# A change to a kernel

A Trainium2 kernel in raw Bass. Each change is traced through the code before it is run; then its result is given, and at the end why.

## The inputs

From the reference program:

~~~python
D_MODEL = 1024
BATCH = 1
SEQ = 256
DEPTH = 2
DEC_BATCH = 8
DEC_SEQ = 4
PAST_LEN = 256
PAGE_SIZE = 128
N_HEADS = 8
HEAD_DIM = D_MODEL // N_HEADS
IDX_HEADS = 8
IDX_DIM = 64
IDX_TOPK = 256
IDX_QBLOCK = 64
ATTN_SCALE = HEAD_DIM ** -0.5
ATTN_SPLITS = (N_HEADS * HEAD_DIM,
               2 * N_HEADS * HEAD_DIM,
               3 * N_HEADS * HEAD_DIM,
               3 * N_HEADS * HEAD_DIM + IDX_HEADS * IDX_DIM,
               3 * N_HEADS * HEAD_DIM + IDX_HEADS * IDX_DIM + IDX_DIM)
ATTN_IN = 3 * N_HEADS * HEAD_DIM + IDX_HEADS * IDX_DIM + IDX_DIM + IDX_HEADS
GM_CHUNK = 128
GM_WIDTH = D_MODEL
GM_GROUPS = 8
GM_GROUP_DIM = GM_WIDTH // GM_GROUPS
D_FF = 2816
N_EXPERTS = 8
TOP_K_EXPERTS = 2
D_FF_EXPERT = 3584
N_ATTN_LAYERS = (DEPTH + 1) // 2
N_GMLP_LAYERS = DEPTH // 2
EPS = 1e-6
NEG = -1e30
kernel_name = 'dsa_gmlp_hybrid_step'
~~~

The reference program's inputs, by name, type and shape:

~~~text
x_prompt: float32 [1, 256, 1024]
x_sample: float32 [8, 4, 1024]
cache_k: float32 [1, 20, 128, 8, 128]
cache_v: float32 [1, 20, 128, 8, 128]
cache_kidx: float32 [1, 20, 128, 64]
page_table: int32 [8, 2]
norm_mix: float32 [2, 1024]
norm_ffn: float32 [2, 1024]
attn_w_in: float32 [1, 1024, 3656]
attn_g_q: float32 [1, 128]
attn_g_k: float32 [1, 128]
attn_g_kidx: float32 [1, 64]
attn_w_out: float32 [1, 1024, 1024]
gm_w_in: float32 [1, 1024, 2048]
gm_ln_g: float32 [1, 1024]
gm_ln_b: float32 [1, 1024]
gm_w_s: float32 [1, 8, 128, 128]
gm_b_s: float32 [1, 8, 128]
gm_w_out: float32 [1, 1024, 1024]
ffn_w_gate: float32 [1, 1024, 2816]
ffn_w_up: float32 [1, 1024, 2816]
ffn_w_down: float32 [1, 2816, 1024]
moe_w_router: float32 [1, 1024, 8]
moe_w_gate: float32 [1, 8, 1024, 3584]
moe_w_up: float32 [1, 8, 1024, 3584]
moe_w_down: float32 [1, 8, 3584, 1024]
~~~

## The kernel

This version passes the check below. Parts that the changes do not touch are left out, as marked.

~~~python
import itertools
from contextlib import ExitStack
import concourse.bass as bass
from concourse import mybir
from concourse.alu_op_type import AluOpType as ALU
F32 = mybir.dt.float32
F32R = mybir.dt.float32r
I32 = mybir.dt.int32
ACT = mybir.ActivationFunctionType
AX = mybir.AxisListType
P = 128
D = 1024
KD = D // P
NP = 256
NSEQ, TS = 8, 4
NS = NSEQ * TS
T = NP + NS
ROWS = [P, P, NS]
H, HD = 8, 128
IH, ID = 8, 64
PAST = 256
PAGES = PAST // P
# ... lines 23 to 27 left out
CH = 512
# ... lines 29 to 31 left out
EPS = 1e-6
NEG = -1e30
MARK = -3e38
MARKED = -2e38
SCALE = HD ** -0.5
# ... lines 37 to 42 stand in the diff
WD = 3
GATE, UP, DOWN = range(3)
HALF = SLOT // 2
BODY = []
# ... lines 47 to 55 left out
class Bank:
# ... lines 57 to 59 left out
    def add(self, name, consumer):
        self.index[name] = len(self.order)
        self.order.append(consumer)
    def ap(self, name):
        return self.banks[self.index[name] % len(self.banks)]
    def full(self, name):
        return self.full_sem, self.index[name] + 1
    def freed(self, name):
        n = self.index[name]
        who = self.order[n]
        return self.freed_sem[who], self.order[:n + 1].count(who)
    def free_sem(self, name):
        return self.freed_sem[self.order[self.index[name]]]
    def room(self, engine, name):
        n = self.index[name] - len(self.banks)
        if n >= 0:
            who = self.order[n]
            engine.wait_ge(self.freed_sem[who], self.order[:n + 1].count(who))
def build(nc, a, out):
    ctx = ExitStack()
    def sem(name):
        return ctx.enter_context(nc.semaphore(name))
    def sb(name, shape, dt=F32, stack=None):
        return (stack or ctx).enter_context(nc.sbuf_tensor(name, shape, dt))
    def both(name, shape, stack=None):
# ... lines 85 to 98 left out
    ident = sb("ident", [P, P])
    ones = sb("ones", [P, P])
    upper = sb("upper", [P, P])
    iota = sb("iota", [P, P])
    epst = sb("epst", [P, 1])
    trunk = ExitStack()
    xT = sb("xT", [P, KD, T], stack=trunk)
    hT, hT_r = both("hT", [P, KD, T], trunk)
    bmask = sb("bmask", [NS, NSEQ], stack=trunk)
    rep4 = sb("rep4", [TS, NS], stack=trunk)
    gT = sb("gT", [P, 35], stack=trunk)
# ... lines 110 to 112 left out
    hE, hE_r = both("hE", [P, KD, T], early)
# ... lines 114 to 119 left out
    rep8 = sb("rep8", [IH, P], stack=early)
    small = sb("small", [35, P], stack=early)
    assert TS * NSEQ + TS + 4 + 2 * P >= SEL0 + H * NS
    selm = sb("selm", [P, 2, NS], stack=early)
    rep32 = sb("rep32", [NS, P], stack=early)
    wi = sb("wi", [P, 2, IH], stack=early)
    wiT = sb("wiT", [IH, NS], stack=early)
    selw = sb("selw", [P, 2, NS], stack=early)
# ... lines 128 to 140 left out
    xin = ktok
    hN = big[:, 0:KD * T].rearrange("p (k t) -> p k t", k=KD)
# ... lines 143 to 163 left out
    pt_i = sb("pt_i", [1, NSEQ * PAGES], I32, stack=early)
    under = ExitStack()
    tok = sb("tok", [P, 3, D], stack=under)
    qz = sb("qz", [P, H * NSEQ, NS], stack=under)
# ... lines 168 to 173 left out
    hL, hL_r = both("hL", [P, KD, T], dense)
# ... lines 175 to 244 left out
    banks = [ctx.enter_context(nc.psum_tensor(f"bank{i}", [P, 512], F32)) for i in range(8)]
    a_full, a_act, a_dve = sem("a_full"), sem("a_act"), sem("a_dve")
    b_full, b_act, b_dve = sem("b_full"), sem("b_act"), sem("b_dve")
    A = Bank(banks[0:6], a_full, {"act": a_act, "dve": a_dve})
# ... lines 249 to 260 stand in the diff
    kt_free, part_used = sem("kt_free"), sem("part_used")
    v_head, v_tail, v_used, o_used = (sem(n) for n in ("v_head", "v_tail", "v_used", "o_used"))
    pair_ok, stat_zero, stat_head = (sem(n) for n in ("pair_ok", "stat_zero", "stat_head"))
    qz_ok = sem("qz_ok")
    stored, kv_stored = sem("stored"), sem("kv_stored")
    ln_ok, lnroot, ws_ok, wsS_ok = (sem(n) for n in ("ln_ok", "lnroot", "ws_ok", "wsS_ok"))
    mk_ok, mix_ok, ln_bad = (sem(n) for n in ("mk_ok", "mix_ok", "ln_bad"))
    moe_zero, neg_m1, ex_ok, sel_ok, items_ok = (sem(n) for n in ("moe_zero", "neg_m1", "ex_ok", "sel_ok", "items_ok"))
    d_head, d_tail, p_tail, d_used = (sem(n) for n in ("d_head", "d_tail", "p_tail", "d_used"))
    h_head, h_tail, hh_head, hh_tail = (sem(n) for n in ("h_head", "h_tail", "hh_head", "hh_tail"))
    q_head, q_tail, q_used = sem("q_head"), sem("q_tail"), sem("q_used")
    usq_ok, usum_ok, r_ok, rk_ok, silu_ok, prod_ok, gelu_ok = (sem(n) for n in
        ("usq_ok", "usum_ok", "r_ok", "rk_ok", "silu_ok", "prod_ok", "gelu_ok"))
    late_ok = sem("late_ok")
    ss_zero, ss_ok, ssum_ok, rroot, uT_ok, wrg_ok = (sem(n) for n in
        ("ss_zero", "ss_ok", "ssum_ok", "rroot", "uT_ok", "wrg_ok"))
    t_full, pg_full, ga_full, sc_full = (sem(n) for n in ("t_full", "pg_full", "ga_full", "sc_full"))
    ro_full, xgr_ok = sem("ro_full"), sem("xgr_ok")
    wcol_zero, wcol_ok, ix_full, to_ok, from_ok, w_ok, y_out = (sem(n) for n in
        ("wcol_zero", "wcol_ok", "ix_full", "to_ok", "from_ok", "w_ok", "y_out"))
    x_set, z_set, xg_in, z_in, xtok_in = (sem(n) for n in ("x_set", "z_set", "xg_in", "z_in", "xtok_in"))
    gathers, scatters = sem("gathers"), sem("scatters")
    heTh_ok, xgh_ok, hoh_ok, yh_ok = (sem(n) for n in ("heTh_ok", "xgh_ok", "hoh_ok", "yh_ok"))
    sg_ok, he_ok, heT_ok, xg_ok, pickT_ok, y_ok, pick_ok, sc_ok = (sem(n) for n in
        ("sg_ok", "he_ok", "heT_ok", "xg_ok", "pickT_ok", "y_ok", "pick_ok", "sc_ok"))
    SCORES = {3 + g: g for g in range(6)}
# ... lines 287 to 294 stand in the diff
        A.add(("qi", p), "act" if p % 2 == 0 else "dve")
    A.add("ki", "dve")
    A.add("wi", "dve")
# ... lines 298 to 309 stand in the diff
        elif n == 2:
            A.add("isel", "dve")
        elif n in SCORES:
# ... lines 313 to 415 left out
    def w3(name, n=CH, k=KD, ring=ring):
        return ring[slot[name]][:, 0:k * n].rearrange("p (k f) -> p k f", k=k)
# ... lines 418 to 440 left out
        return w3(tile, width, ring=ring)[:, :, P * q:P * q + P]
# ... lines 442 to 448 left out
    def value_heads(n):
        return vh[:, (n + 2) % NV, :]
    def of_pair(g, pg, e, part, bank=None):
# ... lines 452 to 485 left out
    x_prompt, x_sample = a["x_prompt"][0], a["x_sample"].rearrange("b t d -> (b t) d")
# ... lines 487 to 497 left out
    N_STORED = 0
    def rows_of(pair, m):
        return pair[0][P * m:P * m + P, :] if m < 2 else pair[1]
# ... lines 501 to 515 stand in the diff
                    pg = sp.value_load(pt_i[0:1, j:j + 1], min_val=0, max_val=n_pool - 1)
                    sp.dma_start(kip[:, j, 0, :], a["cache_kidx"][0][bass.ds(pg, 1), :, :].rearrange("o s d -> (o s) d"))\
                      .then_inc(kip_in, 16)
            if n == RING - 1:
                sp.wait_ge(*A.full(("is", 5)))
                sp.wait_ge(*A.freed("wrep"))
                sp.wait_ge(*A.freed("isel"))
            if name == ("vp", 3):
                for group, pair, rows in (("v", o_v, tok), ("kt", o_k, ktok)):
                    for half in range(2):
                        sp.wait_ge(*A.freed((group, 2, half)))
                    for m in range(3):
                        sp.dma_start(rows_of(pair, m), rows[0:ROWS[m], m, :]).then_inc(kv_stored, 16)
            s, got = n % RING, w_in[n % RING]
            if name == "qi":
                sp.dma_start(tile_cols(s, CH), cols(w_att, QI0, CH)).then_inc(got, 16)
            elif name == "kiwi":
                t = tile_cols(s, SMALLW)
                sp.dma_start(t[:, :, 0:ID], cols(w_att, KI0, ID)).then_inc(got, 16)
                sp.dma_start(t[:, :, ID:2 * ID], cols(w_att, KI0, ID)).then_inc(got, 16)
                sp.dma_start(t[:, :, 2 * ID:SMALLW], cols(w_att, WI0, IH)).then_inc(got, 16)
            elif name[0] in ("q", "k", "v"):
                c0 = {"q": Q0, "k": K0, "v": V0}[name[0]] + CH * name[1]
                sp.dma_start(tile_cols(s, CH), cols(w_att, c0, CH)).then_inc(got, 16)
            elif name[0] in ("kp", "vp"):
                for j in range(2 * PAGES):
                    pg = sp.value_load(pt_i[0:1, 4 * name[1] + j:4 * name[1] + j + 1], min_val=0, max_val=n_pool - 1)
                    src = cache[name[0]][bass.ds(pg, 1), :, :].rearrange("o s c -> (o s) c")
                    sp.dma_start(ring[s][:, D * j:D * j + D], src).then_inc(got, 16)
            elif name[0] == "wo":
                sp.dma_start(tile_cols(s, CH), cols(w_o, CH * name[1], CH)).then_inc(got, 16)
            elif name[0] in ("fg", "fu"):
                w = w_fg if name[0] == "fg" else w_fu
                width = min(CH, DFF - CH * name[1])
                sp.dma_start(tile_cols(s, width), cols(w, CH * name[1], width)).then_inc(got, 16)
# ... lines 551 to 556 left out
            elif name[0] in ("gv", "gu"):
                c0 = (D if name[0] == "gv" else 0) + CH * name[1]
                sp.dma_start(tile_cols(s, CH), cols(w_gi, c0, CH)).then_inc(got, 16)
            elif name[0] == "go":
                sp.dma_start(tile_cols(s, CH), cols(w_go, CH * name[1], CH)).then_inc(got, 16)
        def expert_tile(e, g, kind, c):
            s, got = expert_slot(g), w_in[expert_slot(g)]
            if kind != DOWN:
                w = a["moe_w_gate" if kind == GATE else "moe_w_up"][0]
                src = w[bass.ds(e, 1), :, CH * c:CH * c + CH].rearrange("o (k p) f -> p (o k) f", p=P)
                sp.dma_start(tile_cols(s, CH), src).then_inc(got, 16)
# ... lines 568 to 572 left out
        for g, (kind, c) in enumerate(PRO + BODY):
            if g < RING:
                sp.wait_ge(*stream[N0 + g - RING][1])
            else:
                sp.wait_ge(q_tail, U0 + 2 * (g - RING + 1))
            expert_tile(c // NCH, g, kind, c % NCH)
        sp.wait_ge(items_ok, 1)
        last_item = sp.value_load(cnt_i[0:1, 0:1], min_val=E - 1, max_val=ITEMS - 1)
        def expert_body(i, tiles):
            for t, (kind, c) in enumerate(tiles):
                g = len(PRO) + t
                sp.wait_ge(q_tail, i * HI + (U0 + 2 * (g - RING + 1)))
                expert_tile((i + c // NCH) % E, g, kind, c % NCH)
        with sp.Fori(1, last_item) as i:
# ... lines 587 to 589 left out
    def _(pool):
# ... lines 591 to 595 left out
        def memsets(*pairs):
            for t, v in pairs:
                last = nc.gpsimd.memset(t, v)
            link(last)
# ... lines 600 to 606 stand in the diff
        last.then_inc(zeros, 1)
        memsets((rep8[:], 0.0), (selm4[:], 0.0), (rep32[:], 0.0), (rep4[:], 0.0), (bmask[:], 1.0),
                (vmask3[:], 1.0), (upper[:], 1.0))
        select(rep8[:].rearrange("k (j h t) -> k j h t", j=4, h=IH), ALU.not_equal, 1.0, 0,
# ... lines 611 to 621 left out
        nc.gpsimd.iota(iota[:], [[1, P]], base=0, channel_multiplier=0,
                       allow_small_or_imprecise_dtypes=True).then_inc(const, 1)
        pool.wait_ge(kip_in, 16 * NSEQ * PAGES)
        nc.gpsimd.tensor_copy(kip[:, :, 1, :], kip[:, :, 0, :]).then_inc(kip2_ok, 1)
        def tail_of(n):
            pool.wait_ge(d_head, n + 1)
            nc.gpsimd.tensor_tensor(in_tile(n, ring_r), in_tile(n), its_heads(n).bitcast(F32), ALU.subtract)\
# ... lines 629 to 641 stand in the diff
        pool.wait_ge(smask_ok, 2)
        select(sc0[:], ALU.is_ge, NEG, 0, [[-1, P]], 1)
        select(sc1[:], ALU.is_ge, NEG, P, [[-1, NP]], 1).then_inc(masked, 1)
        pool.wait_ge(*A.freed("wrep"))
# ... lines 646 to 711 left out
    def _(act):
# ... lines 713 to 718 left out
        def copy(dst, src):
            return nc.scalar.activation(dst, src, ACT.Copy)
        def store(dst, src):
            nonlocal N_STORED
            N_STORED += 1
            act.dma_start(dst, src).then_inc(stored, 16)
        split = [0]
        def heads_before(stop):
            while split[0] < stop:
# ... lines 728 to 732 left out
                copy(its_heads(n), in_tile(n)).then_inc(d_head, 1)
                split[0] += 1
        def h_heads(ready, seen, src=hL):
            for c in range(KD):
# ... lines 737 to 761 stand in the diff
            act.wait_ge(*A.full(("qi", p)))
            bank = A.ap(("qi", p))
            for j in range(2):
                h, r = 2 * p + j, slice(ID * j, ID * j + ID)
                copy(qiz[r, h, :], bank[r, 0:T])
                last = copy(qix[r, :, h, :], bank[r, NP:T].rearrange("p (b t) -> p b t", t=TS))
            last.then_inc(a_act, 1)
        take_qi(0)
        act.wait_ge(*B.full(("ssq", 0)))
        nc.scalar.activation(rt[:], B.ap(("ssq", 0))[:, 0:T], ACT.Sqrt, bias=epst[:, 0:1], scale=1.0 / D)\
# ... lines 772 to 774 left out
        h_heads(h_ready, 0, hN)
# ... lines 776 to 779 left out
        nc.scalar.activation(rt[:], B.ap("kissq")[:, 0:T], ACT.Sqrt, scale=1.0 / P).then_inc(b_act, 1)
        heads_before(3)
        for q in range(4):
            act.wait_ge(*A.full(("kipt", q)))
            copy(kipT[:, 4 * q:4 * q + 4, :], A.ap(("kipt", q))[:].rearrange("p (a s) -> p a s", a=4)).then_inc(a_act, 1)
        def take_indexer(n):
            if n == 0:
# ... lines 787 to 789 left out
                copy(kitok[0:NS, 2, :], kio[0:NS, 2, 0:ID]).then_inc(a_act, 1)
                for g in range(2):
                    act.wait_ge(*A.full(("iss", g)))
                    nc.scalar.activation(rls[:, g, :], A.ap(("iss", g))[:, 0:WS], ACT.Relu, scale=ID ** -0.5)\
                      .then_inc(a_act, 1)
            elif n in SCORES:
                g = SCORES[n]
                act.wait_ge(h_tail, KD)
                act.wait_ge(*A.full(("is", g)))
                nc.scalar.activation(rl[:, g, :], A.ap(("is", g))[:], ACT.Relu, scale=ID ** -0.5).then_inc(a_act, 1)
        for n in range(17):
# ... lines 801 to 806 left out
            if n >= 1:
# ... lines 808 to 811 left out
                nc.scalar.activation(rt2[:, j % 2, :], B.ap(("qkn", j))[:, 0:T], ACT.Sqrt, bias=epst[:, 0:1],
                                     scale=1.0 / HD).then_inc(b_act, 1)
# ... lines 814 to 820 left out
        for m in range(3):
            act.wait_ge(*A.full(("v", m, 0)))
            copy(tok[0:ROWS[m], m, 0:CH], A.ap(("v", m, 0))[0:ROWS[m], :]).then_inc(a_act, 1)
        for m in range(3):
            act.wait_ge(*A.full(("kt", m, 0)))
            copy(ktok[0:ROWS[m], m, 0:CH], A.ap(("kt", m, 0))[0:ROWS[m], :]).then_inc(a_act, 1)
# ... lines 827 to 833 left out
        def take_kt(n):
# ... lines 835 to 837 left out
            copy(KT[:, n % 2, 0:4, :], A.ap(("ktr", n, 0))[:].rearrange("p (h s) -> p h s", h=4)).then_inc(a_act, 1)
        def value_head(n):
            act.wait_ge(*arrived_at["vp", n // 4])
            if n >= NV:
                act.wait_ge(v_used, n - NV + 1)
            copy(value_heads(n), value_page(n)).then_inc(v_head, 1)
        def take_pair(i):
# ... lines 845 to 847 left out
            copy(so_sb[:, i % 2, 0:CH], A.ap(("ov", i, 0))[:]).then_inc(a_act, 1)
        take_kt(0)
        value_head(0)
        for b in range(NSEQ):
# ... lines 852 to 854 left out
            if 1 <= b <= NU:
# ... lines 856 to 859 left out
                copy(PT[:, u % 2, :], A.ap(("pt", u))[:]).then_inc(a_act, 1)
            if 2 * b + 2 < NPG:
                take_kt(2 * b + 2)
            if 2 <= b <= NU + 1:
                u = b - 2
                act.wait_ge(*A.full(("o", u)))
                hs, i = unit_heads[u], unit_tile[u]
                nh = len(hs)
                copy(hT[:, hs[0]:hs[0] + nh, P * i:P * i + P],
# ... lines 869 to 877 stand in the diff
            bank = A.ap(("spt", g))
            act.wait_ge(*A.full(("spt", g)))
            copy(own[:, P * g:P * g + P], bank[0:NS, 2 * P:3 * P])
            for pg in range(PAGES):
                for e in range(2):
                    last = copy(of_pair(g, pg, e, 0), of_pair(g, pg, e, 0, bank))
            last.then_inc(stat_head, 1)
        for n in range(3, NPG):
            value_head(n)
# ... lines 887 to 890 left out
        copy(so_rows, B.ap("so")[:, 0:2 * P]).then_inc(b_act, 1)
        act.wait_ge(*B.full("sot"))
        copy(hT[:, :, NP:T], B.ap("sot")[:, 0:H * NS].rearrange("p (h q) -> p h q", h=H)).then_inc(b_act, 1)
        def hidden_head(f):
            act.wait_ge(prod_ok, f + 1)
            copy(hh[:, f, :], hhl[:, f, :]).then_inc(hh_head, 1)
# ... lines 897 to 929 left out
        nc.scalar.activation(rk[0:NS, 2:3], sums[0:NS, T + 2 * E:T + 2 * E + 1], ACT.Sqrt, bias=epst[0:NS, 0:1],
                             scale=1.0 / D)
        nc.scalar.activation(rt[:], sums[:, 0:T], ACT.Sqrt, bias=epst[:, 0:1], scale=1.0 / D).then_inc(b_act, 1)
        for half in range(2):
            heads_before(GV0 + QU * half + QU + WD)
            for m in range(3):
# ... lines 936 to 938 left out
                nc.scalar.activation(gv[0:r, m, CH * half:CH * half + CH], A.ap(("gv", m, half))[0:r, :], ACT.Gelu,
                                     scale=rk[0:r, m:m + 1]).then_inc(a_act, 1)
        for q in range(2):
            act.wait_ge(*A.full(("wst", q)))
            copy(wsT[:, 4 * q:4 * q + 4, :], A.ap(("wst", q))[:].rearrange("p (g i) -> p g i", g=4)).then_inc(a_act, 1)
# ... lines 944 to 981 left out
        for m in range(3):
            for half in range(2):
                act.wait_ge(*A.full(("ho", m, half)))
                r = ROWS[m]
                nc.scalar.activation(token_rows(m, 0)[:, CH * half:CH * half + CH], A.ap(("ho", m, half))[0:r, :], ACT.Copy,
                                     scale=rtok[0:r, m:m + 1]).then_inc(hoh_ok, 1)
# ... lines 988 to 1024 left out
        def act_body(i, tiles):
            halves = 2 * len(tiles)
            last = tiles is LAST
            for p in range(3, halves if last else halves + 3):
# ... lines 1029 to 1037 left out
                if p == TURN_PICK + 2 and last:
                    act.wait_ge(pg_full, 1)
                    copy(pickT[:, 0:T], banks[7][:, 0:T]).then_inc(pickT_ok, 1)
# ... lines 1041 to 1049 left out
            for half in range(2):
                part = slice(CH * half, CH * half + CH)
                if last:
                    copy(ysbh[:, part], banks[4 + half][:]).then_inc(yh_ok, 1)
# ... lines 1054 to 1064 left out
    def _(dve):
# ... lines 1066 to 1072 left out
        def tails_before(stop):
            while split[0] < stop:
                n = split[0]
                dve.wait_ge(d_head, n + 1)
                v.tensor_tensor(in_tile(n, ring_r), in_tile(n), its_heads(n).bitcast(F32), ALU.subtract)\
                 .then_inc(d_tail, 1)
                split[0] += 1
        def h_tail_of(c):
            turned[0] += 1
            dve.wait_ge(h_head, turned[0])
            v.tensor_tensor(hL_r[:, c, :], hL[:, c, :], hT_r[:, c, :].bitcast(F32), ALU.subtract).then_inc(h_tail, 1)
# ... lines 1084 to 1090 stand in the diff
            if m == 0:
                v.tensor_copy(rt[:], usq[:, 0, :]).then_inc(usum_ok, 1)
            else:
# ... lines 1094 to 1107 stand in the diff
        link(v.tensor_scalar(madd_t[:], vmask[:], 1.0, -NEG, ALU.subtract, ALU.mult))
        dve.wait_ge(sq_act, 1)
        link(v.tensor_tensor(hT[:, 0:4, :], hT[:, 0:4, :], hT[:, 4:8, :], ALU.add))
        link(v.tensor_tensor(hT[:, 0:2, :], hT[:, 0:2, :], hT[:, 2:4, :], ALU.add))
        v.tensor_tensor(hT[:, 0, :], hT[:, 0, :], hT[:, 1, :], ALU.add).then_inc(sq_dve, 1)
        dve.wait_ge(zeros, 1)
        def take_qi(p):
            dve.wait_ge(*A.full(("qi", p)))
            bank = A.ap(("qi", p))
# ... lines 1117 to 1120 left out
            last.then_inc(a_dve, 1)
        take_qi(1)
        dve.wait_ge(*B.freed(("ssq", 0)))
        v.scalar_tensor_tensor(out=kieps[:], in0=rt[:], scalar=EPS * P, in1=rt[:], op0=ALU.mult, op1=ALU.mult)\
         .then_inc(kieps_ok, 1)
        dve.wait_ge(kieps_ok, 1)
        link(v.reciprocal(rt[:], rt[:]))
# ... lines 1128 to 1133 stand in the diff
                               op0=ALU.mult, op1=ALU.mult).then_inc(a_dve, 1)
        dve.wait_ge(*A.full("wi"))
# ... lines 1136 to 1147 stand in the diff
            dve.wait_ge(*A.freed("isel"))
            link(v.tensor_tensor(scs[:, PAST:WS], scs[:, PAST:WS], vmask[:], ALU.mult))
            link(v.tensor_tensor(scs[:, PAST:WS], scs[:, PAST:WS], madd_t[:], ALU.add))
        def scores():
            for i, scx in ((0, sc0), (1, sc1)):
                w = P * (i + 1)
                per = CH // w
                for h in range(IH):
# ... lines 1156 to 1159 left out
                    if h == 0:
                        ins = v.tensor_scalar(scx[:], src, wi[:, i, h:h + 1], None, ALU.mult)
# ... lines 1162 to 1171 left out
        def rounds():
# ... lines 1173 to 1185 left out
            v.tensor_scalar(sc0[:], sc0[:], MARKED, NEG, ALU.is_gt, ALU.mult).then_inc(smask_ok, 1)
            v.tensor_scalar(sc1[:], sc1[:], MARKED, NEG, ALU.is_gt, ALU.mult).then_inc(smask_ok, 1)
            link(v.tensor_scalar(scs[:], scs[:], MARKED, NEG, ALU.is_gt, ALU.mult))
            link(v.tensor_tensor(scs[:, PAST:WS], scs[:, PAST:WS], madd_t[:], ALU.min))
            v.tensor_copy(madd_s[:, 0:PAST], scs[:, 0:PAST])
            link(v.tensor_scalar(scs[:, PAST:WS], scs[:, PAST:WS], NEG, None, ALU.subtract))
            own = madd_s[:, PAST:PAST + NS].rearrange("p (b t) -> p b t", t=TS)
            link(v.tensor_tensor(own, scs[:, PAST:WS].unsqueeze(1).broadcast_to([NS, NSEQ, TS]),
                                 bmask[:].unsqueeze(2).broadcast_to([NS, NSEQ, TS]), ALU.mult))
            v.tensor_scalar(madd_s[:, PAST:PAST + NS], madd_s[:, PAST:PAST + NS], NEG, None, ALU.add).then_inc(mk_ok, 1)
            yield
        choosing = itertools.chain(scores(), rounds())
        for n in range(16):
            dve.wait_ge(*B.freed(("qkn", n)))
            link(v.reciprocal(rt2[:, n % 2, :], rt2[:, n % 2, :]))
# ... lines 1201 to 1206 stand in the diff
                next(choosing, None)
        for _ in choosing:
            pass
        for name, dst in (("v", tok), ("kt", ktok)):
            for m in range(3):
                r = ROWS[m]
                dve.wait_ge(*A.full((name, m, 1)))
                v.tensor_copy(dst[0:r, m, CH:D], A.ap((name, m, 1))[0:r, :]).then_inc(a_dve, 1)
        def softmax_in(u, rows, nh, w, bank, mask, freed=a_dve):
            half = sm[0:rows, u % 2, 0:nh * w].rearrange("p (h w) -> p h w", h=nh)
            if u >= 2:
                dve.wait_ge(*A.full(("pt", u - 2) if u - 2 < NU else ("spt", u - 2 - NU)))
# ... lines 1219 to 1226 left out
        def softmax_out(u, rows, nh, w, half):
            dve.wait_ge(exp_ok, u + 1)
            link(v.reciprocal(st[0:rows, 2 * (u % 2) + 1, 4:4 + nh], st[0:rows, 2 * (u % 2) + 1, 0:nh]))
            v.tensor_tensor(half, half, st[0:rows, 2 * (u % 2) + 1, 4:4 + nh].unsqueeze(2).broadcast_to([rows, nh, w]),
                            ALU.mult).then_inc(p_ok, 1)
        def take_kt(n):
# ... lines 1233 to 1235 left out
            v.tensor_copy(KT[:, n % 2, 4:8, :], A.ap(("ktr", n, 1))[:].rearrange("p (h s) -> p h s", h=4))\
             .then_inc(a_dve, 1)
        def value_tail(n):
            dve.wait_ge(v_head, n + 1)
            v.tensor_tensor(value_page(n, ring_r), value_page(n), value_heads(n).bitcast(F32), ALU.subtract)\
             .then_inc(v_tail, 1)
        def take_pair(i):
# ... lines 1243 to 1245 left out
            v.tensor_copy(so_sb[:, i % 2, CH:D], A.ap(("ov", i, 1))[:]).then_inc(a_dve, 1)
# ... lines 1247 to 1249 left out
        for b in range(NSEQ):
            if b == NSEQ - 1:
                dve.wait_ge(*A.full("mrep"))
                v.tensor_copy(maddr[:], A.ap("mrep")[:, 0:PAST + NS]).then_inc(a_dve, 1)
# ... lines 1254 to 1263 left out
        dve.wait_ge(*A.freed("mrep"))
        halves = []
        for g in range(2):
            dve.wait_ge(*B.full(("ss", g)))
# ... lines 1268 to 1276 stand in the diff
            for pg in range(PAGES):
                for e in range(2):
                    last = v.tensor_tensor(of_pair(g, pg, e, 1), of_pair(g, pg, e, 0, A.ap(("spt", g))),
                                           of_pair(g, pg, e, 0).bitcast(F32), ALU.subtract)
            last.then_inc(a_dve, 1)
        for n in range(3, NPG):
            value_tail(n)
# ... lines 1284 to 1286 left out
        def residual(name, m):
            dve.wait_ge(*A.full((name, m)))
            v.tensor_tensor(xT[:, m, :], xT[:, m, :], A.ap((name, m))[:, 0:T], ALU.add).then_inc(a_dve, 1)
# ... lines 1290 to 1304 left out
        for f in range(NFB):
# ... lines 1306 to 1308 left out
            v.tensor_tensor(sg[:, f % 2, :], A.ap(("fg", f))[:, 0:T], rt[:], ALU.mult).then_inc(a_dve, 1)
# ... lines 1310 to 1313 left out
            v.tensor_tensor(hhl[:, f, :], A.ap(("fu", f))[:, 0:T], rt[:], ALU.mult).then_inc(a_dve, 1)
            dve.wait_ge(*A.freed(("fu", f)))
            dve.wait_ge(silu_ok, f + 1)
            v.tensor_tensor(hhl[:, f, :], hhl[:, f, :], sg[:, f % 2, :], ALU.mult).then_inc(prod_ok, 1)
# ... lines 1318 to 1335 left out
        v.tensor_tensor(wrg[:], wr[:], gT[:, 24:32].unsqueeze(2).broadcast_to([P, KD, E]), ALU.mult).then_inc(wrg_ok, 1)
# ... lines 1337 to 1543 left out
    def _(pe):
        mm = nc.tensor.matmul
        tr = nc.tensor.transpose
# ... lines 1547 to 1559 left out
        def project(group, tile, col, ready, rhs=hT, k=KD, width=P, ncols=T):
            A.room(pe, group)
            for c in range(k):
                if ready is not None:
                    pe.wait_ge(ready[0], ready[1] + c)
                last = mm(A.ap(group)[0:width, 0:ncols], tile[:, c, col:col + width], rhs[:, c, 0:ncols],
                          start=(c == 0), stop=(c == k - 1))
            last.then_inc(a_full, 1)
        def spare(bank, left, right, times):
            for _ in range(times):
                mm(bank[:], left, right, start=True, stop=True)
# ... lines 1571 to 1576 left out
        def project_split(group, n, tails, ready=None, heads=hT_r):
# ... lines 1578 to 1580 left out
            for c in range(KD):
                if ready is not None:
                    pe.wait_ge(h_tail, ready + c)
# ... lines 1584 to 1586 left out
            last.then_inc(a_full, 1)
        def to_tokens(group, src, m, half, ready):
# ... lines 1589 to 1593 left out
            last.then_inc(a_full, 1)
        def project_tokens_split(name, half, n0, tails, seen=None):
            for m in range(3):
                A.room(pe, (name, m, half))
            for q in range(QU):
                pe.wait_ge(*its_tails_ready(n0 + q))
                if seen is not None:
                    pe.wait_ge(h_tail, seen + 2 * q + 2)
                w_h, w_l = its_heads(n0 + q), in_tile(n0 + q, ring_r)
                for m in range(3):
                    tokens = slice(P * m, P * m + ROWS[m])
                    for j in range(2):
                        c = 2 * q + j
                        read, last = three(A.ap((name, m, half))[0:ROWS[m], :], w_h[:, j, :], w_l[:, j, :],
                                           hT_r[:, c, tokens], tails[:, c, tokens],
                                           c == 0, c == KD - 1, False)
                    if q == QU - 1:
# ... lines 1611 to 1630 stand in the diff
                mm(B.ap(("ssq", 0))[:, 0:T], ones[:], hT[:, 0, :], start=True, stop=True).then_inc(b_full, 1)
        weights("kiwi")
        kw = w3("kiwi", SMALLW)
        project("ki", kw, 0, None, hE)
        A.room(pe, "wi")
        for m in range(2):
            for c in range(KD):
                mm(A.ap("wi")[:, IH * m:IH * m + IH], hE[:, c, P * m:P * m + P], kw[:, c, 2 * ID:SMALLW],
                   start=(c == 0), stop=(c == KD - 1))
        for c in range(KD):
            last = mm(A.ap("wi")[0:IH, 64:64 + NS], kw[:, c, 2 * ID:SMALLW], hE[:, c, NP:T],
                      start=(c == 0), stop=(c == KD - 1))
        last.then_inc(a_full, 1)
        B.room(pe, "kissq")
        pe.wait_ge(kieps_ok, 1)
        mm(B.ap("kissq")[:, 0:T], ident[:], kieps[:], start=True, stop=False)
        pe.wait_ge(kisq_ok, 1)
        mm(B.ap("kissq")[:, 0:T], ones[:], kisq[:], start=False, stop=True).then_inc(b_full, 1)
        pe.wait_ge(kip2_ok, 1)
        for q in range(4):
            A.room(pe, ("kipt", q))
            for j in range(4):
# ... lines 1653 to 1664 stand in the diff
                    last = tr(A.ap("kio")[0:ROWS[m], P * m:P * m + P], kiT[:, P * m:P * m + ROWS[m]], ident[:])
                last.then_inc(a_full, 1)
                pe.wait_ge(*A.freed(("qi", 2)))
                pe.wait_ge(*A.freed(("qi", 3)))
                for g in range(2):
                    A.room(pe, ("iss", g))
                    for j in range(4):
# ... lines 1672 to 1674 left out
                        pe.wait_ge(*A.freed(("kipt", b // 2)))
# ... lines 1676 to 1678 left out
                    last.then_inc(a_full, 1)
                return
            if n == 2:
                A.room(pe, "isel")
                pe.wait_ge(*A.freed("wrep"))
# ... lines 1684 to 1686 left out
                last.then_inc(a_full, 1)
            if n in SCORES:
# ... lines 1689 to 1697 left out
                last.then_inc(a_full, 1)
        def head_ssq(n):
            B.room(pe, ("qkn", n))
            pe.wait_ge(qsq, n + 1)
            mm(B.ap(("qkn", n))[:, 0:T], ones[:], sq2[:, n % 2, :], start=True, stop=True).then_inc(b_full, 1)
# ... lines 1703 to 1715 left out
        def keys_turn(n):
            weights(("kp", n // 4))
            page = ring[slot[("kp", n // 4)]][:, D * (n % 4):D * (n % 4) + D]
            for q in range(2):
# ... lines 1720 to 1723 left out
                last.then_inc(a_full, 1)
# ... lines 1725 to 1747 left out
        for b in range(NSEQ):
            if b == NSEQ - 1:
                A.room(pe, "mrep")
                pe.wait_ge(mk_ok, 1)
                mm(A.ap("mrep")[:, 0:PAST + NS], rep32[:], madd_s[:], start=True, stop=True).then_inc(a_full, 1)
            if b < NU:
# ... lines 1754 to 1758 left out
                last.then_inc(a_full, 1)
            keys_turn(2 * b + 1)
            keys_dot(2 * b)
            if 1 <= b <= NU:
# ... lines 1763 to 1767 left out
                last.then_inc(a_full, 1)
# ... lines 1769 to 1771 left out
            if 2 <= b <= NU + 1:
                u = b - 2
                A.room(pe, ("o", u))
                pe.wait_ge(*A.freed(("pt", u)))
                nk = unit_tile[u] + 1
                for j, h in enumerate(unit_heads[u]):
                    for kc in range(nk):
                        last = mm(A.ap(("o", u))[:, P * j:P * j + P], tok[:, kc, P * h:P * h + P],
                                  PT[:, u % 2, P * (nk * j + kc):P * (nk * j + kc) + P],
# ... lines 1781 to 1788 stand in the diff
            s = sm[:, (NU + g) % 2, :]
            for pg in range(PAGES):
                tr(A.ap(("spt", g))[:, P * pg:P * pg + P], s[:, P * pg:P * pg + P], ident[:])
            tr(A.ap(("spt", g))[0:NS, PAST:PAST + P], s[:, PAST:PAST + NS], ident[:]).then_inc(a_full, 1)
        B.room(pe, "so")
        so = B.ap("so")
        pe.wait_ge(*A.freed(("spt", 1)))
        def values_of_pair(i):
            outs = [A.ap(("ov", i, half))[:] for half in range(2)]
            for half in range(2):
                A.room(pe, ("ov", i, half))
            for n in range(4 * i, 4 * i + 4):
# ... lines 1801 to 1806 left out
                for half in range(2):
                    part = slice(CH * half, CH * half + CH)
                    last = mm(outs[half], left, value_page(n, ring_r)[:, part], start=False, stop=(n == 4 * i + 3))
                    if n == 4 * i + 3:
                        last.then_inc(a_full, 1)
# ... lines 1812 to 2084 left out
~~~

## The check

Each version is built for the chip and then run in the instruction-level simulator with its race detector on. The run must end, and the outputs must be finite and agree with the reference within bounds. A version can fail by a data race, a semaphore race, a deadlock, NaN or inf, wrong values, a read of memory that it has not written, or a refusal by the build. The simulator fills memory that was never written with NaN and refuses most reads of bytes that still belong to an earlier tile.

## Change 1, to the kernel above

~~~diff
--- before.py
+++ after.py
@@ -37,6 +37,8 @@
 MAXBLK = (T + P - 1) // P
 ITEMS = E * MAXBLK
 FAR = 1000.0
+PAR_AT = 2
+G_OF = (0, 16, 8, 24)
 QU = 4
 WRING = 4
 NV = 5
@@ -249,12 +251,12 @@
     B = Bank(banks[6:8], b_full, {"act": b_act, "dve": b_dve})
     w_in = [sem(f"w_in{i}") for i in range(RING)]
     x_in = [sem(f"x_in{i}") for i in range(3)]
+    warm, xc_ok = sem("warm"), sem("xc_ok")
     par_in, pt_in, kip_in, gm_in, wr_in, ws_in = (sem(n) for n in
         ("par_in", "pt_in", "kip_in", "gm_in", "wr_in", "ws_in"))
     const, zeros, chain, achain, pchain = (sem(n) for n in ("const", "zeros", "chain", "achain", "pchain"))
     sq_act, sq_dve, root, h_ready = (sem(n) for n in ("sq_act", "sq_dve", "root", "h_ready"))
     par_ok, kisq_ok, kiroot, kiT_ok, kip2_ok, kieps_ok = (sem(n) for n in ("par_ok", "kisq_ok", "kiroot", "kiT_ok", "kip2_ok", "kieps_ok"))
-    hg_ready = sem("hg_ready")
     score_ok, masked, smask_ok, selw_ok = (sem(n) for n in ("score_ok", "masked", "smask_ok", "selw_ok"))
     qsq, qroot, qk_ok = (sem(n) for n in ("qsq", "qroot", "qk_ok"))
     neg_ok, exp_ok, p_ok = (sem(n) for n in ("neg_ok", "exp_ok", "p_ok"))
@@ -287,8 +289,9 @@
     NU = 6
     unit_tile = [0, 0, 1, 1, 1, 1]
     unit_heads = [range(0, 4), range(4, 8), range(0, 2), range(2, 4), range(4, 6), range(6, 8)]
-    A.add("par", "dve")
     for c in range(KD):
+        if c == PAR_AT:
+            A.add("par", "act")
         A.add(("xt", c), "dve")
     B.add(("ssq", 0), "act")
     for p in range(4):
@@ -298,12 +301,12 @@
     B.add("kissq", "act")
     for q in range(4):
         A.add(("kipt", q), "act")
-    A.add("wrep", "dve")
     for n in range(16):
         A.add(("qk", n), "dve")
         if n:
             B.add(("qkn", n - 1), "act")
         if n == 0:
+            A.add("wrep", "dve")
             A.add("kio", "act")
             for g in range(2):
                 A.add(("iss", g), "act")
@@ -501,15 +504,14 @@
     block = ctx.enter_context(nc.Block())
     @block.sync
     def _(sp):
-        sp.dma_start(pt_i[0:1, :], a["page_table"].rearrange("(o b) n -> o (b n)", o=1)).then_inc(pt_in, 16)
-        for m in range(1, 3):
+        for m in range(3):
             src = x_prompt[P * m:P * m + P, :] if m < 2 else x_sample
             sp.dma_start(xin[0:ROWS[m], m, :], src).then_inc(x_in[m], 16)
         for n, (name, _) in enumerate(stream):
             if n >= RING:
                 sp.wait_ge(*stream[n - RING][1])
             if n == 1:
-                sp.wait_ge(par_in, 16 * 8)
+                sp.wait_ge(par_in, 16 * 6)
             if n == 3:
                 sp.wait_ge(pt_in, 16)
                 for j in range(NSEQ * PAGES):
@@ -600,7 +602,8 @@
         def select(t, op, fill, base, pattern, cm):
             return nc.gpsimd.affine_select(out=t, in_=t, compare_op=op, fill=fill, base=base, pattern=pattern,
                                            channel_multiplier=cm)
-        memsets((ident[:], 0.0), (ones[:], 1.0), (epst[:], EPS))
+        nc.gpsimd.memset(ones[:], 1.0).then_inc(warm, 1)
+        memsets((ident[:], 0.0), (epst[:], EPS))
         select(ident[:], ALU.not_equal, 1.0, 0, [[-1, P]], 1).then_inc(const, 1)
         for t in (qiz, qix):
             last = nc.gpsimd.memset(t[:], 0.0)
@@ -629,13 +632,13 @@
               .then_inc(p_tail, 1)
         for n in range(VQ0):
             tail_of(n)
+        pool.wait_ge(*A.freed(("kipt", 3)))
+        memsets((qz[:], 0.0))
         pool.wait_ge(score_ok, 2)
         select(sc0[:], ALU.is_ge, NEG, 0, [[-1, P]], 1)
         select(sc1[:], ALU.is_ge, NEG, P, [[-1, NP]], 1).then_inc(masked, 1)
         for n in range(VQ0, F0):
             tail_of(n)
-        pool.wait_ge(*A.freed(("kipt", 3)))
-        memsets((qz[:], 0.0))
         pool.wait_ge(*A.freed(("qk", H - 1)))
         nc.gpsimd.tensor_copy(qz[:, :, 0:TS].rearrange("p (h b) t -> p h b t", h=H),
                               qT[:, :, NP:T].rearrange("p h (b t) -> p h b t", t=TS)).then_inc(qz_ok, 1)
@@ -737,25 +740,30 @@
                 act.wait_ge(ready, seen + c + 1)
                 copy(hT_r[:, c, :], src[:, c, :]).then_inc(h_head, 1)
         start_counters(act, y_out)
-        act.dma_start(xin[:, 0, :], x_prompt[0:P, :]).then_inc(x_in[0], 16)
-        for r, w in enumerate((a["norm_mix"][0], a["norm_ffn"][0], a["norm_mix"][1], a["norm_ffn"][1])):
-            act.dma_start(small[8 * r:8 * r + 8, :], w.rearrange("(c p) -> c p", p=P)).then_inc(par_in, 16)
+        for r, w in enumerate((a["norm_mix"], a["norm_ffn"])):
+            act.dma_start(small[16 * r:16 * r + 16, :], w.rearrange("l (c p) -> (l c) p", p=P)).then_inc(par_in, 16)
         act.dma_start(small[32:33, :], a["attn_g_q"]).then_inc(par_in, 16)
         act.dma_start(small[33:34, :], a["attn_g_k"]).then_inc(par_in, 16)
         act.dma_start(small[34:35, 0:ID], a["attn_g_kidx"]).then_inc(par_in, 16)
         act.dma_start(small[34:35, ID:P], a["attn_g_kidx"]).then_inc(par_in, 16)
+        act.dma_start(pt_i[0:1, :], a["page_table"].rearrange("(o b) n -> o (b n)", o=1)).then_inc(pt_in, 16)
         def raw_heads(n, name, chunks, dst):
             for m in chunks:
                 act.wait_ge(*A.freed((name, m)))
-                nc.scalar.activation(dst[:, m, :], xT[:, m, :], ACT.Copy, scale=gT[:, 8 * n + m:8 * n + m + 1])\
+                nc.scalar.activation(dst[:, m, :], xT[:, m, :], ACT.Copy, scale=gT[:, G_OF[n] + m:G_OF[n] + m + 1])\
                   .then_inc(h_head, 1)
                 k = KD * (n - 1) + m
                 if k >= 2:
                     act.wait_ge(usum_ok, k - 1)
                 nc.scalar.activation(usq[:, m % 2, :], xT[:, m, :], ACT.Square).then_inc(usq_ok, 1)
-        act.wait_ge(*A.freed(("xt", 3)))
+        for c in range(KD):
+            if c == PAR_AT:
+                act.wait_ge(*A.full("par"))
+                copy(gT[:], A.ap("par")[:, 0:35]).then_inc(a_act, 1)
+            act.wait_ge(*A.full(("xt", c)))
+            copy(xT[:, c, :], A.ap(("xt", c))[:, 0:T]).then_inc(xc_ok, 1)
+        act.wait_ge(xc_ok, KD)
         nc.scalar.activation(hT[:, 0:4, :], xT[:, 0:4, :], ACT.Square)
-        act.wait_ge(*A.freed(("xt", KD - 1)))
         nc.scalar.activation(hT[:, 4:8, :], xT[:, 4:8, :], ACT.Square).then_inc(sq_act, 1)
         act.wait_ge(zeros, 1)
         def take_qi(p):
@@ -869,9 +877,9 @@
                      A.ap(("o", u))[:, 0:nh * P].rearrange("p (h t) -> p h t", h=nh)).then_inc(a_act, 1)
         act.wait_ge(stored, 16 * N_STORED)
         act.wait_ge(kv_stored, 16 * 6)
-        value_head(1)
         for g in range(2):
             exps(NU + g, P, 1, PAST + NS)
+        value_head(1)
         value_head(2)
         act.wait_ge(stat_zero, 1)
         for g in range(2):
@@ -1084,7 +1092,7 @@
         def raw_tail(n, m, heads):
             turned[0] += 1
             dve.wait_ge(h_head, turned[0])
-            v.scalar_tensor_tensor(out=hL_r[:, m, :], in0=xT[:, m, :], scalar=gT[:, 8 * n + m:8 * n + m + 1],
+            v.scalar_tensor_tensor(out=hL_r[:, m, :], in0=xT[:, m, :], scalar=gT[:, G_OF[n] + m:G_OF[n] + m + 1],
                                    in1=heads[:, m, :].bitcast(F32), op0=ALU.mult, op1=ALU.subtract).then_inc(h_tail, 1)
             k = KD * (n - 1) + m
             dve.wait_ge(usq_ok, k + 1)
@@ -1094,14 +1102,12 @@
                 dve.wait_ge(usum_ok, k)
                 v.tensor_tensor(rt[:], rt[:], usq[:, m % 2, :], ALU.add).then_inc(usum_ok, 1)
         start_counters(dve, q_tail)
-        dve.wait_ge(*A.full("par"))
-        v.tensor_copy(gT[:], A.ap("par")[:, 0:35]).then_inc(a_dve, 1)
         for c in range(KD):
             dve.wait_ge(*A.full(("xt", c)))
             if c == 0:
                 dve.wait_ge(*A.freed("par"))
-            v.tensor_scalar(hE[:, c, :], A.ap(("xt", c))[:, 0:T], gT[:, c:c + 1], None, ALU.mult).then_inc(hg_ready, 1)
-            v.tensor_copy(xT[:, c, :], A.ap(("xt", c))[:, 0:T]).then_inc(a_dve, 1)
+            dve.wait_ge(xc_ok, c + 1)
+            v.tensor_scalar(hE[:, c, :], A.ap(("xt", c))[:, 0:T], gT[:, c:c + 1], None, ALU.mult).then_inc(a_dve, 1)
         dve.wait_ge(const, 2)
         link(v.tensor_reduce(selm[:], selm4[:], AX.X, ALU.add))
         link(v.tensor_reduce(vmask[:], vmask3[:], AX.X, ALU.add))
@@ -1128,6 +1134,10 @@
         for c in range(KD):
             v.tensor_tensor(hN[:, c, :], hE[:, c, :], rt[:], ALU.mult).then_inc(h_ready, 1)
         take_qi(3)
+        dve.wait_ge(*A.full("wi"))
+        for c in range(KD):
+            dve.wait_ge(h_head, c + 1)
+            v.tensor_tensor(hE_r[:, c, :], hN[:, c, :], hT_r[:, c, :].bitcast(F32), ALU.subtract).then_inc(h_tail, 1)
         dve.wait_ge(*B.freed("kissq"))
         link(v.reciprocal(rt[:], rt[:]))
         v.scalar_tensor_tensor(out=kiT[:], in0=A.ap("ki")[:, 0:T], scalar=gT[:, 34:35], in1=rt[:],
@@ -1136,12 +1146,6 @@
         v.tensor_scalar(wi[:], A.ap("wi")[:, 0:2 * IH].rearrange("p (m h) -> p m h", m=2), IH ** -0.5, None, ALU.mult)
         v.tensor_scalar(wiT[:], A.ap("wi")[0:IH, 64:64 + NS], IH ** -0.5, None, ALU.mult).then_inc(a_dve, 1)
         dve.wait_ge(*A.freed("wi"))
-        for c in range(KD):
-            dve.wait_ge(h_head, c + 1)
-            v.tensor_tensor(hE_r[:, c, :], hN[:, c, :], hT_r[:, c, :].bitcast(F32), ALU.subtract).then_inc(h_tail, 1)
-        dve.wait_ge(*A.full("wrep"))
-        v.tensor_tensor(selw[:, 0, :], selm[:, 0, :], A.ap("wrep")[:, 0:NS], ALU.mult)
-        v.tensor_tensor(selw[:, 1, :], selm[:, 1, :], A.ap("wrep")[:, 0:NS], ALU.mult).then_inc(a_dve, 1)
         def take_sample_scores():
             dve.wait_ge(*A.full("isel"))
             v.tensor_copy(scs[:], A.ap("isel")[0:NS, 0:WS]).then_inc(a_dve, 1)
@@ -1201,6 +1205,10 @@
             dst, g = (qT, 32) if n < 8 else (kT, 33)
             v.scalar_tensor_tensor(out=dst[:, n % 8, :], in0=A.ap(("qk", n))[:, 0:T], scalar=gT[:, g:g + 1],
                                    in1=rt2[:, n % 2, :], op0=ALU.mult, op1=ALU.mult).then_inc(a_dve, 1)
+            if n == 0:
+                dve.wait_ge(*A.full("wrep"))
+                v.tensor_tensor(selw[:, 0, :], selm[:, 0, :], A.ap("wrep")[:, 0:NS], ALU.mult)
+                v.tensor_tensor(selw[:, 1, :], selm[:, 1, :], A.ap("wrep")[:, 0:NS], ALU.mult).then_inc(a_dve, 1)
             if n == 2:
                 take_sample_scores()
             for _ in range(0 if n < 4 else 1 if n < 9 else 2):
@@ -1268,9 +1276,9 @@
             half = softmax_in(NU + g, P, 1, PAST + NS, B.ap(("ss", g)), maddr[:], b_dve)
             softmax_max(NU + g, P, 1, half, B.freed(("ss", g)))
             halves.append(half)
-        value_tail(1)
         for g in range(2):
             softmax_out(NU + g, P, 1, PAST + NS, halves[g])
+        value_tail(1)
         value_tail(2)
         for g in range(2):
             dve.wait_ge(stat_head, g + 1)
@@ -1611,20 +1619,25 @@
                         last.then_inc(a_full, 1)
                 read.then_inc(d_used, 1)
         start_counters(pe, q_used)
+        pe.wait_ge(warm, 1)
+        spare(A.ap(("xt", 0))[:, 0:P], ones[:], ones[:], 12)
         pe.wait_ge(const, 1)
-        pe.wait_ge(par_in, 16 * 8)
-        tr(A.ap("par")[:, 0:35], small[:], ident[0:35, 0:35]).then_inc(a_full, 1)
         for m in range(3):
             pe.wait_ge(x_in[m], 16)
         for c in range(KD):
+            if c == PAR_AT:
+                pe.wait_ge(par_in, 16 * 6)
+                tr(A.ap("par")[:, 0:35], small[:], ident[0:35, 0:35]).then_inc(a_full, 1)
             A.room(pe, ("xt", c))
+            if c:
+                spare(A.ap(("xt", c))[:, 0:P], ones[:], ones[:], 1)
             for m in range(3):
                 r = ROWS[m]
                 last = tr(A.ap(("xt", c))[:, P * m:P * m + r], xin[0:r, m, P * c:P * c + P], ident[0:r, 0:r])
             last.then_inc(a_full, 1)
         weights("qi")
         for p in range(4):
-            project(("qi", p), w3("qi"), P * p, (hg_ready, 1) if p == 0 else None, hE)
+            project(("qi", p), w3("qi"), P * p, A.freed(("xt", 0)) if p == 0 else None, hE)
             if p == 1:
                 B.room(pe, ("ssq", 0))
                 pe.wait_ge(sq_dve, 1)
@@ -1653,12 +1666,12 @@
                 last = tr(A.ap(("kipt", q))[:, P * j:P * j + P],
                           kip[:, 4 * q + j, :, :].rearrange("p a d -> p (a d)"), ident[:])
             last.then_inc(a_full, 1)
-        A.room(pe, "wrep")
-        pe.wait_ge(*A.freed("wi"))
-        pe.wait_ge(const, 2)
-        mm(A.ap("wrep")[:, 0:NS], rep8[:], wiT[:], start=True, stop=True).then_inc(a_full, 1)
         def indexer(n):
             if n == 0:
+                A.room(pe, "wrep")
+                pe.wait_ge(*A.freed("wi"))
+                pe.wait_ge(const, 2)
+                mm(A.ap("wrep")[:, 0:NS], rep8[:], wiT[:], start=True, stop=True).then_inc(a_full, 1)
                 A.room(pe, "kio")
                 pe.wait_ge(*A.freed("ki"))
                 for m in range(3):
@@ -1781,8 +1794,8 @@
                                   start=(kc == 0), stop=(kc == nk - 1))
                 last.then_inc(a_full, 1)
         A.room(pe, ("spt", 0))
-        pe.wait_ge(v_head, 2)
-        spare(A.ap(("spt", 0)), value_heads(1)[:, 0:P], value_heads(1)[:, 0:CH], 12)
+        pe.wait_ge(v_head, 1)
+        spare(A.ap(("spt", 0)), value_heads(0)[:, 0:P], value_heads(0)[:, 0:CH], 13)
         for g in range(2):
             A.room(pe, ("spt", g))
             pe.wait_ge(p_ok, NU + g + 1)
~~~

### Trace

1. The hunks in order.
   - Constants: `PAR_AT`, `G_OF`.
   - Semaphores: `warm` and `xc_ok` added, `hg_ready` removed.
   - Bank order: `par` moves before `("xt", 2)` and its consumer becomes act; `wrep` moves after `("qk", 0)`.
   - SP: loads all three `xin` parts, no longer loads `pt_i`, and waits `par_in` for 96.
   - Pool: `ones` memset increments `warm`; the `qz` memset moves before `score_ok`.
   - ACT: two norm DMAs instead of four, takes the `pt_i` load, and copies `gT` and `xT` from PSUM. `value_head(1)` moves after the two `exps`.
   - DVE: only `hE` in the first loop, `hE_r` tails before `kissq`, `selw` inside n == 0, `value_tail(1)` later, `G_OF` in `raw_tail`.
   - PE: spare matmuls, `par` at c == 2, `project` readiness on `a_dve`, `wrep` inside `indexer(0)`, final spare on `value_heads(0)`.

2. Bank numbers in A (6 banks): xt0 0, xt1 1, par 2, xt2 3, xt3 4, xt4 5, xt5 6, xt6 7, xt7 8, qi 9 to 12, ki 13, wi 14, kipt 15 to 18, qk0 19, wrep 20, kio 21, iss 22 and 23, qk1 24, qk2 25, isel 26. PE increments `a_full` for xt0, xt1, par, xt2, so full("par") is 3 and full(xt2) is 4, which the code order gives. Before the first reuse no room is needed. xt5 waits `a_dve` 1, xt6 waits `a_dve` 2, and xt7 waits `a_act` 1, the par copy.

3. Can the opening deadlock? DVE at c = 0 waits freed("par"), which is `a_act` 1. ACT gets there after copying xt0 and xt1. PE reaches par at c = 2 without needing a DVE release; the wait there is `par_in` 96. ACT issued exactly six DMAs of 16 before any wait shown there. PE then runs to xt4, and xt5 needs DVE's first release, which par has unlocked. No cycle.

4. Do two engines meet in one bank? ACT reads bank c and increments `xc_ok`; DVE reads the same bank only after `xc_ok` c + 1. PE rewrites it only after `a_dve`, thus after both readers. The spares write columns 0:128 after `A.room`, and the transposes follow on the same queue; the Trainium skill's PSUM page says matmuls land in issue order. The first 12 spares use bank 0 before anyone else and read `ones` after `warm`. Each spare has start and stop, and the transposes rewrite all T columns that are read. Closed.

5. Who uses `xT` and `gT`? ACT waits `xc_ok` 8 before squaring, which covers its own writes. DVE has waited `xc_ok` 8, so later residual writes are ordered. DVE reads `gT` after `a_act` 1. Later ACT readers of `gT` sit behind DVE releases that follow that wait. `sq_act` still comes after both squares.

6. `project(("qi", 0))` now waits `a_dve` at 1 + c. Since par is no longer a DVE entry, freed(xt0) is 1, and increment c + 1 belongs to `hE[:, c, :]`. At c = 7 it waits for 8. qi1 to qi3 follow on the same queue. Correct.

7. Parameter layout: `"l (c p) -> (l c) p"` puts mix0 in rows 0-7 and mix1 in 8-15; ffn0 is 16-23 and ffn1 24-31. Old numbering n = 0..3 was mix0, ffn0, mix1, ffn1, so `G_OF = (0, 16, 8, 24)` maps each one. `wrg` reads 24:32, still ffn1; columns 32 to 34 are unmoved. All 35 rows of `small` are written before the transpose.

8. Loads: `pt_i` is on ACT's queue, and SP waits `pt_in` 16 at n == 3 before `value_load`. `x_in[0]` gets one 16 from SP, and PE waits on all three. Pool: `ones` has its own increment; `ident` and `epst` are linked before the select that gives `const`. The first shown ACT reader of `epst` waits full(ssq), downstream of PE's const wait.

9. DVE tails moved up. `hE_r` overwrites `hE`; are PE's readers finished? The added `dve.wait_ge(*A.full("wi"))` is behind qi, ki and both wi groups on PE. The DVE read for `hN` precedes `h_ready`, then ACT's `h_head`, then this write. Deadlock? ACT's `h_heads` needs `h_ready`, given before `take_qi(3)`. PE reaches wi with rooms xt6 and xt7 only. ACT rewrites `rt` for `kissq` only after h_ready 8, so `hN`'s reads are past. Closed.

10. `wrep` move. DVE's release order is xt0-7, qi1, qi3, ki, wi, qk0, wrep, and the code does ki, wi, then qk0 and wrep inside n == 0: matching. PE's fulls need qk0 before `indexer(0)`; the unchanged qk0-before-kio order of the passing list agrees with that, though the calling loop is left out. qk0 in bank 1 waits freed ki, wrep in bank 2 waits freed wi.

11. New cycle? qk2 (25) now needs qk0 freed where it needed wrep. DVE frees qk0 after qkn0, whose sum belongs to iteration 1 by the B list and ACT's `if n >= 1`, ahead of qk2. DVE then waits full wrep, issued in PE iteration 0. isel (26) needs wrep freed, by DVE's n = 0 step, and neither `kio` nor the shown `iss` waits need wrep. `isel` also has the explicit wait on freed wrep before `selw` use. SP's wait is beside full(is5), later still. No cycle in the printed lines.

12. `qz` memset earlier. It no longer follows `score_ok`. Could it clobber scratch still live? Its guard is freed(kipt3), meaning PE finished the transposes of `kip`. `qz` is 64 × 32 × 4 = 8192 bytes per partition, and `kip`, 16 × 2 × 64 × 4, is 8192 too, which fits an overlay on that buffer. The allocation lines are left out, so nothing more can be claimed. Pool cannot block there: kipt needs `kip2_ok`, given earlier, and ACT's kipt copies stand right behind `heads_before(3)` and kissq. The link remains before the later copy into `qz`.

13. Value heads. ACT now does both `exps`, then head 1; DVE does both softmax_out, then tail 1. DVE's max steps need only the score banks, ACT's exps need DVE's max, and softmax_out needs `exp_ok`; none shown needs head 1. The counts of `v_head` and `v_tail` keep their order, and the `stored` and `kv_stored` waits still precede `value_head(1)`. The spare reads head 0 after `v_head` 1. Its slot is (0 + 2) % 5 = 2, next rewritten by head 5 after `v_used` 1, which PE gives after the spare. The operands keep their shapes, and 13 repeats into room-checked bank spt0 are overwritten by the transposes in the parts that are read.

14. Nothing found fails. The riskiest new access is the early `qz` memset, closed as far as shown by `pool.wait_ge(*A.freed(("kipt", 3)))`; next is the `hE_r` overwrite, closed by the added full("wi") wait. Left-out readers of `gT` or `par_in` remain a small doubt. The forecast is a pass.

Verdict before the run: it passes the check (chance of passing: 86 in 100).

### Result

The version passed the check. It also gave the right result on a Trainium2 chip.

## Why change 1 passed

A near version failed with a data race:

~~~text
PsumBankConflict: PSUM bank conflict (core 0): DVE READ(bank1) and the earlier PE WRITE(bank1) both use PSUM bank 1, partitions 0-31, and nothing orders them: the earlier instruction is PE instruction #220 and engine DVE is only synchronized with PE instructions through #196.
Prior Instruction I-5093 :  PE Matmult out=[dt.float32@bank1_set:[[512, 128], [1, 288]]] in=[dt.float32r@hT_r_set+2016:[[2304, 128], [1, 288]], dt.float32r@ring2_r_set+3840:[[4096, 128], [1, 128]]] start_tensor_calc=False stop_tensor_calc=True tile_size=(128, 128) tile_position=(0, 0)  update:S[a_full]++1
[cut]
~~~

From that version to this one:

~~~diff
--- before.py
+++ after.py
@@ -1147,7 +1147,4 @@
         v.tensor_scalar(wiT[:], A.ap("wi")[0:IH, 64:64 + NS], IH ** -0.5, None, ALU.mult).then_inc(a_dve, 1)
         dve.wait_ge(*A.freed("wi"))
-        dve.wait_ge(*A.full("wrep"))
-        v.tensor_tensor(selw[:, 0, :], selm[:, 0, :], A.ap("wrep")[:, 0:NS], ALU.mult)
-        v.tensor_tensor(selw[:, 1, :], selm[:, 1, :], A.ap("wrep")[:, 0:NS], ALU.mult).then_inc(a_dve, 1)
         def take_sample_scores():
             dve.wait_ge(*A.full("isel"))
@@ -1209,4 +1206,8 @@
             v.scalar_tensor_tensor(out=dst[:, n % 8, :], in0=A.ap(("qk", n))[:, 0:T], scalar=gT[:, g:g + 1],
                                    in1=rt2[:, n % 2, :], op0=ALU.mult, op1=ALU.mult).then_inc(a_dve, 1)
+            if n == 0:
+                dve.wait_ge(*A.full("wrep"))
+                v.tensor_tensor(selw[:, 0, :], selm[:, 0, :], A.ap("wrep")[:, 0:NS], ALU.mult)
+                v.tensor_tensor(selw[:, 1, :], selm[:, 1, :], A.ap("wrep")[:, 0:NS], ALU.mult).then_inc(a_dve, 1)
             if n == 2:
                 take_sample_scores()
~~~

A place that is easy to break is the release order of `wrep` and `("qk", 0)`. `Bank.freed` turns a name into a count of `a_dve` taken from the order of `A.add`. DVE's code must therefore release in that order: eight `xt`, qi1, qi3, ki, wi make 12, then `("qk", 0)` is 13 and `wrep` 14. This version keeps it, since the `selw` pair stands under `if n == 0:` after the `("qk", 0)` release.

In the near version the same pair stood before the loop over n, so `wrep`'s increment came 13th. `A.room(pe, ("qk", 2))` (entry 25, bank 1, waiting for entry 19, `("qk", 0)`) was met by it. PE could write bank 1 while DVE had still to read `("qk", 0)` there. The message fits: its matmul reads `hT_r_set+2016` (chunk 7 of 288) and `ring2_r_set+3840` (7 × 512 + 256, head 2), so it is very likely the last matmul of `("qk", 2)`. The DVE read is likely that of `("qk", 0)`; the message does not name it.

The rule on counts comes from the code, the bank conflict from the message. The PSUM page says two engines in one bank and quadrant raise an error. The near version's behaviour on a chip was not run.

The trace in hindsight. The forecast was right. Step 10 decided it: it compared DVE's release order with the list, "ki, wi, then qk0 and wrep inside n == 0: matching", and step 11 saw that `("qk", 2)` now depends on `("qk", 0)`. Three steps overstate. Step 3 counts "exactly six DMAs of 16" on ACT, which holds for `par_in` only, since the `pt_i` load is a seventh. Step 9 says that PE reaches wi "with rooms xt6 and xt7 only"; those are the rooms of ki and wi, while the qi projections before them need xt2 to xt5, and the `ssq` matmul waits for `sq_dve`. Step 13 says that DVE's max steps "need only the score banks", but `softmax_in` also waits for `A.full(("pt", u - 2))`, and the mask `maddr` must be there. Step 14 ranked the `qz` memset and the `hE_r` overwrite above this place, though the near run shows that the order of releases was a fragile one too. Step 12 noted only that the sizes fit an overlay of `qz` on `kip`, whose allocation is left out. Steps 10 and 13 lean on the left-out calling loop and on the left-out `v_used` increment. The pass settles these doubts for the simulator, including the left-out readers of `gT` and `par_in`; this version's chip run gave the right result too.

To carry over. When a bank user is moved in a list whose semaphore counts come from list position, check that each consuming engine's code releases its banks in the same order as the list, and work out which later entry reuses each bank.
